# A change to a kernel

A Trainium2 kernel in Tile for eight cores. Each change is traced through the code before it is run; then its result is given, and at the end why.

## The reference

~~~python
import math
import jax, jax.numpy as jnp
from jax import lax
import numpy as np
D_MODEL = 1024
BATCH = 1
SEQ = 1024
DEPTH = 2
N_A = DEPTH // 2
N_B = DEPTH - N_A
N_HEADS = 16
HEAD_DIM = D_MODEL // N_HEADS
CONV_W = 31
FFN_DIM = 2816
FFN_CONV_W = 3
PLE_DIM = 256
Q_BLOCK = 128
LN_EPS = 1e-5
DN_ALPHA = (2.0 * DEPTH) ** 0.25
DN_BETA = (8.0 * DEPTH) ** -0.25
kernel_name = "yoco_conformer_stickbreaking_hybrid"
def layer_norm(x, g, b):
    xf = x.astype(jnp.float32)
    mu = jnp.mean(xf, axis=-1, keepdims=True)
    var = jnp.mean(jnp.square(xf - mu), axis=-1, keepdims=True)
    y = (xf - mu) * lax.rsqrt(var + LN_EPS)
    return (y * g.astype(jnp.float32) + b.astype(jnp.float32)).astype(x.dtype)
def causal_dwconv(x, w, b):
    k = w.shape[0]
    y = lax.conv_general_dilated(
        x, w[:, None, :].astype(x.dtype), window_strides=(1,), padding=[(k - 1, 0)],
        dimension_numbers=("NWC", "WIO", "NWC"), feature_group_count=x.shape[-1])
    return y + b
def conformer_conv(x, pw1_w, pw1_b, dw_w, dw_b, ln_g, ln_b, pw2_w, pw2_b):
    h = x @ pw1_w + pw1_b
    a, g = jnp.split(h, 2, axis=-1)
    h = a * jax.nn.sigmoid(g)
    h = causal_dwconv(h, dw_w, dw_b)
    h = layer_norm(h, ln_g, ln_b)
    h = jax.nn.silu(h)
    return h @ pw2_w + pw2_b
def stick_breaking_attention(q, k, v):
    b, s, h, dh = q.shape
    nb = s // Q_BLOCK
    scale = 1.0 / math.sqrt(dh)
    kh = jnp.transpose(k, (0, 2, 1, 3))
    vh = jnp.transpose(v, (0, 2, 1, 3))
    qb = jnp.transpose(q.reshape(b, nb, Q_BLOCK, h, dh), (1, 0, 3, 2, 4))
    t0s = jnp.arange(nb, dtype=jnp.int32) * Q_BLOCK
    ts = jnp.arange(s, dtype=jnp.int32)
    def block(args):
        qblk, t0 = args
        z = jnp.einsum('bhqd,bhkd->bhqk', qblk, kh).astype(jnp.float32) * scale
        tq = t0 + jnp.arange(Q_BLOCK, dtype=jnp.int32)
        mask = ts[None, :] < tq[:, None]
        log_1m = jnp.where(mask, jax.nn.log_sigmoid(-z), 0.0)
        rev = lax.cumsum(log_1m, axis=3, reverse=True)
        log_a = jax.nn.log_sigmoid(z) + (rev - log_1m)
        a = jnp.where(mask, jnp.exp(log_a), 0.0)
        return jnp.einsum('bhqk,bhkd->bhqd', a.astype(vh.dtype), vh)
    out = lax.map(block, (qb, t0s))
    return jnp.transpose(out, (1, 0, 3, 2, 4)).reshape(b, s, h * dh)
def conv_gated_ffn(x, w_up, w_gate, conv_w, conv_b, w_down):
    u = x @ w_up
    g = causal_dwconv(x @ w_gate, conv_w, conv_b)
    return (jax.nn.silu(g) * u) @ w_down
def setup_float32(seed: int = 0) -> dict:
    key = jax.random.key(0)
    ks = jax.random.split(key, 32)
    D, F = D_MODEL, FFN_DIM
    def nrm(k, shape, scale):
        return jax.random.normal(k, shape, jnp.float32) * scale
    return {
        "x": nrm(ks[0], (BATCH, SEQ, D), 1.0),
        "p": nrm(ks[1], (DEPTH, BATCH, SEQ, PLE_DIM), 1.0),
        "a_pw1_w": nrm(ks[2], (N_A, D, 2 * D), D ** -0.5),
        "a_pw1_b": nrm(ks[3], (N_A, 2 * D), 0.02),
        "a_dw_w": nrm(ks[4], (N_A, CONV_W, D), CONV_W ** -0.5),
        "a_dw_b": nrm(ks[5], (N_A, D), 0.02),
        "a_ln_g": 1.0 + nrm(ks[6], (N_A, D), 0.02),
        "a_ln_b": nrm(ks[7], (N_A, D), 0.02),
        "a_pw2_w": nrm(ks[8], (N_A, D, D), D ** -0.5 * DN_BETA),
        "a_pw2_b": nrm(ks[9], (N_A, D), 0.02),
        "b_wq": nrm(ks[10], (N_B, D, D), D ** -0.5),
        "kv_wk": nrm(ks[11], (D, D), D ** -0.5),
        "kv_wv": nrm(ks[12], (D, D), D ** -0.5 * DN_BETA),
        "b_wo": nrm(ks[13], (N_B, D, D), D ** -0.5 * DN_BETA),
        "ln_mix_g": 1.0 + nrm(ks[14], (DEPTH, D), 0.02),
        "ln_mix_b": nrm(ks[15], (DEPTH, D), 0.02),
        "ffn_w_up": nrm(ks[16], (DEPTH, D, F), D ** -0.5),
        "ffn_w_gate": nrm(ks[17], (DEPTH, D, F), D ** -0.5),
        "ffn_conv_w": nrm(ks[18], (DEPTH, FFN_CONV_W, F), FFN_CONV_W ** -0.5),
        "ffn_conv_b": nrm(ks[19], (DEPTH, F), 0.02),
        "ffn_w_down": nrm(ks[20], (DEPTH, F, D), F ** -0.5 * DN_BETA),
        "ple_w_gate": nrm(ks[21], (DEPTH, D, D), D ** -0.5),
        "ple_w_proj": nrm(ks[22], (DEPTH, PLE_DIM, D), PLE_DIM ** -0.5 * DN_BETA),
        "ln_ffn_g": 1.0 + nrm(ks[23], (DEPTH, D), 0.02),
        "ln_ffn_b": nrm(ks[24], (DEPTH, D), 0.02),
    }
def reference_float32(x, p, a_pw1_w, a_pw1_b, a_dw_w, a_dw_b, a_ln_g, a_ln_b, a_pw2_w, a_pw2_b,
              b_wq, kv_wk, kv_wv, b_wo, ln_mix_g, ln_mix_b,
              ffn_w_up, ffn_w_gate, ffn_conv_w, ffn_conv_b, ffn_w_down,
              ple_w_gate, ple_w_proj, ln_ffn_g, ln_ffn_b):
    b, s, d = x.shape
    k_shared = None
    v_shared = None
    for i in range(DEPTH):
        if i < N_A:
            mix = conformer_conv(x, a_pw1_w[i], a_pw1_b[i], a_dw_w[i], a_dw_b[i],
                                 a_ln_g[i], a_ln_b[i], a_pw2_w[i], a_pw2_b[i])
        else:
            j = i - N_A
            if k_shared is None:
                k_shared = (x @ kv_wk).reshape(b, s, N_HEADS, HEAD_DIM)
                v_shared = (x @ kv_wv).reshape(b, s, N_HEADS, HEAD_DIM)
            q = (x @ b_wq[j]).reshape(b, s, N_HEADS, HEAD_DIM)
            mix = stick_breaking_attention(q, k_shared, v_shared) @ b_wo[j]
        x = layer_norm(DN_ALPHA * x + mix, ln_mix_g[i], ln_mix_b[i])
        ffn = conv_gated_ffn(x, ffn_w_up[i], ffn_w_gate[i], ffn_conv_w[i], ffn_conv_b[i], ffn_w_down[i])
        ple = jax.nn.sigmoid(x @ ple_w_gate[i]) * (p[i] @ ple_w_proj[i])
        x = layer_norm(DN_ALPHA * x + ffn + ple, ln_ffn_g[i], ln_ffn_b[i])
    return x
_drawn_inputs = setup_float32
def setup_float32(seed=0):
    import zlib
    import numpy as np
    out = dict(_drawn_inputs(seed))
    spreads = {}
    factors = {'a_pw1_b': 8.0,
     'a_dw_b': 6.757,
     'a_ln_g': 62.629,
     'a_ln_b': 66.828,
     'a_pw2_b': 23.549,
     'ffn_conv_b': 8.0}
    for name, (base, spread) in spreads.items():
        noise = np.random.default_rng([zlib.crc32(name.encode()), seed]).standard_normal(out[name].shape)
        drawn = base * np.exp(spread * noise) if base else spread * noise
        out[name] = __import__('jax').numpy.asarray(drawn.astype(out[name].dtype))
    for name, factor in factors.items():
        out[name] = (out[name] * factor).astype(out[name].dtype)
    return out
def setup_inputs():
    return {k: jnp.asarray(v).astype(jnp.bfloat16) for k, v in setup_float32(0).items()}
def reference(**inputs):
    out = reference_float32(**{k: v.astype(jnp.float32) for k, v in inputs.items()})
    return jax.tree.map(lambda v: v.astype(jnp.bfloat16), out)
~~~

## The kernel

This version passes the check below. Parts that the changes do not touch are left out, as marked.

~~~python
import numpy as np
import ml_dtypes
import concourse.bass as bass
from concourse import mybir
BF = mybir.dt.bfloat16
F32 = mybir.dt.float32
F16 = mybir.dt.float16
ACTF = mybir.ActivationFunctionType
OP = mybir.AluOpType
ALPHA = float((2.0 * 2) ** 0.25)
EPS = 1e-5
MASKV = -60000.0
D = 1024
TAPS = 31
FS = 352
# ... lines 16 to 29 left out
def _constants():
    i = np.arange(128)
    ident = np.eye(128)
# ... lines 33 to 36 left out
    cb = np.concatenate([ident, negl, negone, mask, mean], axis=1).astype(np.float32)
    pair = 0.5 * (i[:, None] % 64 == i[None, :] % 64)
    meanf = np.full((128, 128), 1.0 / D)
    neghalf = np.full((128, 64), -0.5)
    eps = np.concatenate([np.zeros((128, 1)), np.full((128, 1), EPS / 128)], axis=1)
    cf = np.concatenate([pair, meanf, neghalf, eps, np.ones((128, 128))], axis=1).astype(np.float32)
    return cb.astype(ml_dtypes.bfloat16), cf
def kernel(tc, ins, outs):
    nc = tc.nc
    G8 = [list(range(8))]
    out = outs[0]
    cb_np, cf_np = _constants()
    cb_d = nc.inline_tensor(cb_np, name="cst_b")
# ... lines 50 to 62 stand in the diff
        def sm(name):
# ... lines 64 to 70 stand in the diff
            else:
                t = U.tile([128, 2, D], BF, name=f"xtok{h}{q}", offset=q * 4096)
            o = h * 512 + q * 256
            nc.sync.dma_start(out=t[:], in_=ins["x"][0, o:o + 256, :].rearrange("(a p) d -> p a d", p=128))
# ... lines 75 to 80 stand in the diff
        for s in (1, 0):
# ... lines 82 to 96 stand in the diff
        maskt = cb[:, 3, :]
        meanw = cb[:, 4, :]
        pairf = cf[:, 0:128]
        meanf = cf[:, 128:256]
        neghalf = cf[:, 256:320]
        epsf = cf[:, 320:322]
        onesf = cf[:, 322:450]
        x0T = []
        def load_xT(h):
            xT = P.tile([128, 8, 512], BF, name=f"x0T{h}", tag=f"XA{h}")
            for q in range(2):
                ps = big(f"xtr{h}{q}")
                psb = ps[:].bitcast(BF).rearrange("p a b -> p (a b)").rearrange("p (a k t) -> p k a t", a=2, k=8)
                for a in range(2):
                    for k in range(8):
                        nc.tensor.transpose(psb[:, k, a, :], x_tok[h, q][:, a, k * 128:(k + 1) * 128], ident)
                dst = xT[:, :, q * 256:(q + 1) * 256].rearrange("p k (a t) -> p k a t", a=2)
                nc.vector.tensor_copy(dst[:, :, 0, :], psb[:, :, 0, :])
# ... lines 115 to 139 stand in the diff
        for k in range(PT):
            nc.vector.tensor_scalar(diag[:, k, :], ident, vT[:, k:k + 1], None, OP.mult)
        HGO = 8192 + PT * 256
        hg = U2.tile([128, 32 + 1024], BF, name="hg", offset=HGO)
        nc.vector.memset(hg[:, 0:32], 0.0)
        SGO = HGO + 2112
        def glu(h):
            ps = big(f"glu{h}")
            for s in (1, 0):
                for k in range(8):
                    nc.tensor.matmul(ps[:, s, :], pw1[:, k, s, :], x0T[h][:, k, :], start=(k == 0), stop=(k == 7))
            sg = U2.tile([128, 512], BF, name=f"sg{h}", tag="sg", offset=SGO)
            nc.scalar.activation(sg[:], ps[:, 1, :], ACTF.Sigmoid, bias=bg)
            nc.vector.scalar_tensor_tensor(
                hg[:, 32 + 512 * h:32 + 512 * h + 512], ps[:, 0, :], ba, sg[:], op0=OP.add, op1=OP.mult
# ... lines 155 to 157 left out
        hsend = []
        for h in range(2):
            t = P.tile([128, 3, 512], BF, name=f"hsend{h}")
            nc.gpsimd.memset(t[96:128, 2, :], 0.0)
# ... lines 162 to 167 stand in the diff
                out=vrow2[r0:r0 + 6, 0:MW[m]],
                in_=ins["ffn_conv_w"].rearrange("l k f -> (l k) f")[:, m * 128:m * 128 + MW[m]],
# ... lines 170 to 177 stand in the diff
                out=pw2b[nh * 64:nh * 64 + 64, :], in_=ins["a_pw2_b"][0, nh * 512:nh * 512 + 512].partition_broadcast(64)
            )
        xres = []
        for h in range(2):
            t = U.tile([128, 512], BF, name=f"xres{h}", offset=31744 + 1024 * h)
            for nh in range(2):
                nc.sync.dma_start(
                    out=t[nh * 64:nh * 64 + 64, :],
                    in_=ins["x"][0, bass.ds(pid_sp * 64 + h * 512, 64), nh * 512:nh * 512 + 512],
                )
            xres.append(t)
        bc = {}
        def load_bc(nm):
            t = P.tile([128, 2, 512], BF, name=f"bc_{nm}")
            for nh in range(2):
                nc.sync.dma_start(
# ... lines 194 to 219 stand in the diff
        load_bc("ln_mix_b")
        ptok = U.tile([128, 2, 256], BF, name="ptok", offset=33792)
        for h in range(2):
            nc.sync.dma_start(
# ... lines 224 to 237 stand in the diff
            nc.gpsimd.tensor_scalar(t[:], xres[h][:], ALPHA, None, OP.mult)
            nc.gpsimd.tensor_tensor(t[:], t[:], pw2b[:], OP.add)
            r0.append(t)
        convps = {}
        def conv_dve(h):
            acc = U2.tile([128, 512], F32, name=f"acc{h}", tag="acc", bufs=2, offset=0)
            for k in range(PT, TAPS):
                o = 512 * h + k + 2
                if k == PT:
                    nc.vector.tensor_scalar(acc[:], hg[:, o:o + 512], vT[:, k:k + 1], dwb, OP.mult, OP.add)
# ... lines 248 to 252 left out
        def conv_pe(h, k0, k1):
            if k0 == 0:
                convps[h] = sm(f"dw{h}")
            for k in range(k0, k1):
                o = 512 * h + k + 2
                nc.tensor.matmul(convps[h][:], diag[:, k, :], hg[:, o:o + 512], start=(k == 0), stop=(k == PT - 1))
        def conv_fin(h, acc):
            hc = P.tile([128, 512], BF, name=f"hc{h}", tag=f"asend{h}")
            nc.vector.tensor_tensor(hc[:], acc[:], convps[h][:], OP.add)
# ... lines 262 to 300 stand in the diff
            nc.vector.bn_stats(st[:], y[:])
            mv = P.tile([128, 2], F32, name=f"mv{nm}", tag="mv", bufs=2)
            nc.vector.bn_aggr(mv[:], st[:])
            yield
            pp = sm(f"pp{nm}")
            nc.tensor.matmul(pp[:, 0:2], onesf, epsf, start=True, stop=False)
            nc.tensor.matmul(pp[:, 0:2], pairf, mv[:], start=False, stop=True)
            pv = P.tile([128, 2], F32, name=f"pv{nm}", tag="pv", bufs=2)
            nc.vector.tensor_copy(pv[:], pp[:, 0:2])
            dm = P.tile([128, 1], F32, name=f"dm{nm}", tag="dm", bufs=2)
            nc.vector.tensor_tensor(dm[:], mv[:, 0:1], pv[:, 0:1], OP.subtract)
            v = P.tile([128, 1], F32, name=f"v{nm}", tag="v", bufs=2)
            vi = nc.vector.scalar_tensor_tensor(v[:], dm[:], dm[:], pv[:, 1:2], op0=OP.mult, op1=OP.add)
            rs = P.tile([128, 1], F32, name=f"rs{nm}", tag="rs", bufs=2)
            nc.gpsimd.tensor_tensor(rs[:], v[:], neghalf[:, 0:1], OP.pow)
            yg = P.tile([128, 512], F32, name=f"yg{nm}", tag="yg", bufs=2)
            with tc.issue_after(vi.ins):
                nc.vector.scalar_tensor_tensor(yg[:], y[:], pv[:, 0:1], bc[gname][:, l, :], op0=OP.subtract, op1=OP.mult)
            xo = P.tile([128, 512], BF, name=f"xo{nm}", tag="xo", bufs=4)
            for q in range(2):
                nc.vector.scalar_tensor_tensor(
# ... lines 322 to 328 stand in the diff
            for f in range(4):
                nc.tensor.transpose(psb[:, f].rearrange("p a t -> p (a t)"), xo[:, f * 128:(f + 1) * 128], ident)
            xt = P.tile([128, 8, 64], BF, name=f"xt{nm}", tag=f"xt{h}", bufs=2)
            dst = xt[:].rearrange("p (a f) t -> p f a t", a=2)
            nc.vector.tensor_copy(dst, psb)
            return xt
        def allgather(cc, sem, dst, src):
            inc = cc.remote_dma_broadcast_einops(dst[:], src[:], remote_sem=sem, repeat="R p k t -> S p k (R t)")
            cc.wait_inc(sem, inc, acquire=[dst[:]])
        def a2a(cc, sem, dst, src):
            inc = cc.remote_dma_broadcast_einops(
                dst[:], src[:], remote_sem=sem, rearrange="R p (S t) -> S p R t", sizes={"t": 64}
            )
            cc.wait_inc(sem, inc, acquire=[dst[:]])
# ... lines 343 to 351 stand in the diff
            nc.scalar.copy(Gt[0:M, m, c0:c0 + 512], ps[0:M, 0, :])
            t0 = U2.tile([128, 512], BF, name=f"t0_{l}{h}{m}", tag="t0", bufs=2, offset=6400)
            nc.vector.tensor_scalar(t0[0:M], Gt[0:M, m, c0 - 2:c0 + 510], cw(l, 0, m), cbias(l, m), OP.mult, OP.add)
            t1 = U2.tile([128, 512], BF, name=f"t1_{l}{h}{m}", tag="t1", bufs=2, offset=6400 + 2048)
            nc.vector.scalar_tensor_tensor(
                t1[0:M], Gt[0:M, m, c0 - 1:c0 + 511], cw(l, 1, m), t0[0:M], op0=OP.mult, op1=OP.add
            )
            t2 = U2.tile([128, 512], BF, name=f"t2_{l}{h}{m}", tag="t2", bufs=2, offset=6400 + 4096)
            nc.vector.scalar_tensor_tensor(
                t2[0:M], Gt[0:M, m, c0:c0 + 512], cw(l, 2, m), t1[0:M], op0=OP.mult, op1=OP.add
            )
# ... lines 363 to 368 stand in the diff
            return Gt
        def a2a_h(cc, sem, HT, h):
            inc = cc.remote_dma_broadcast_einops(
                HT[:].rearrange("p r m t -> p (r m) t"), hsend[h][:], remote_sem=sem,
                rearrange="R p m (S t) -> S p (R m) t", sizes={"t": 64},
            )
            cc.wait_inc(sem, inc, acquire=[HT[:]])
        pT = P.tile([128, 2, 2, 128], BF, name="pT")
        def make_pT():
            for l in range(2):
                ps = sm(f"pT{l}")
                psb = ps[:].bitcast(BF)[:, 0:256].rearrange("p (k t) -> p k t", k=2)
                for k in range(2):
                    nc.tensor.transpose(psb[:, k, :], ptok[:, l, k * 128:(k + 1) * 128], ident)
                nc.vector.tensor_copy(pT[:, l], psb)
        def ple_r(l, h, xt, xo, plg, plp):
# ... lines 385 to 398 stand in the diff
                dnps[h] = big(f"dn{l}{h}")
            ps = dnps[h]
            for R in range(R0, R1):
                for m in range(3):
                    M = MW[m]
                    for nh in range(2):
                        nc.tensor.matmul(
                            ps[nh * 64:nh * 64 + 64, 0, :], HT[0:M, R, m, :], wd[R][0:M, m, nh * 512:nh * 512 + 512],
                            start=(R == 0 and m == 0), stop=(R == 7 and m == 2), skip_group_check=True,
                        )
# ... lines 409 to 412 left out
        def mix_out(l, h, lhs, w, resid):
            ps = big(f"mx{l}{h}")
            tok_mm(ps[:, 0, :], lhs, lambda k: w[:, k, :], 8)
            return add_res(f"m{l}{h}", resid, ps)
        xT, xo, r, ln, y = {}, {}, {}, {}, {}
        C1 = [P.tile([128, 8, 64], BF, name=f"C1{h}", tag=f"C{h}") for h in range(2)]
        X1 = [P.tile([128, 8, 512], BF, name=f"X1{h}", tag=f"XB{h}") for h in range(2)]
        with tc.collective(replica_groups=G8, shared_outs=[t[:] for t in C1 + X1], sems=4) as cc:
            s = cc.sems
            acc = conv_dve(0)
            conv_pe(0, 0, PT)
# ... lines 424 to 458 stand in the diff
            s = cc.sems
            ffn_m(0, 0, 1, X1[0], wug, Gt)
            ffn_m(0, 0, 2, X1[0], wug, Gt)
            a2a_h(cc, s[0], HT[0], 0)
# ... lines 463 to 480 stand in the diff
            uo = [0]
            def ut(shape, dt, name):
                n = int(np.prod(shape[1:])) * mybir.dt.size(dt)
                t = U.tile(shape, dt, name=name, offset=uo[0])
                uo[0] += (n + 63) // 64 * 64
                return t
            QT = ut([128, 1024], BF, "QT")
# ... lines 488 to 494 left out
            def qk(h):
                ps = big(f"qk{h}")
                for i in range(2):
# ... lines 498 to 501 left out
                    else:
                        nc.vector.tensor_copy(KT[:, 512 * h:512 * h + 512], ps[:, 1, :])
                    yield
            def vv(h):
                ps = sm(f"v{h}")
                for j in range(4):
                    for k in range(8):
                        nc.tensor.matmul(
                            ps[:, j * 128:(j + 1) * 128], X2[h][:, k, j * 128:(j + 1) * 128], wqkv[:, k, 2, :],
                            start=(k == 0), stop=(k == 7),
                        )
# ... lines 513 to 523 stand in the diff
        with tc.collective(replica_groups=G8, shared_outs=[t[:] for t in C2 + X3], sems=4) as cc:
            s = cc.sems
            def attn_sp(h):
# ... lines 527 to 529 left out
                def z_step(J):
                    c0 = max(0, 128 * J - 512 * h)
                    z = big(f"z{h}{J}")
                    for e in range(2):
                        nc.tensor.matmul(
                            z[:, e, c0:512], KT[e * 64:e * 64 + 64, J * 128:(J + 1) * 128],
                            QT[e * 64:e * 64 + 64, 512 * h + c0:512 * h + 512], start=True, stop=False,
                            skip_group_check=True,
# ... lines 538 to 544 left out
                def n_step(J):
                    c0 = max(0, 128 * J - 512 * h)
                    N = 512 - c0
                    diagb = 128 * J >= 512 * h
                    cs = c0 + 128 if diagb else c0
                    z, sp = zs[J], sps[J]
                    Sp = S[0]
                    for e in range(2):
                        nc.tensor.matmul(z[:, e, c0:512], negl, sp[:, e, c0:512], start=False, stop=Sp is None, skip_group_check=True)
                    if Sp is not None:
                        for e in range(2):
                            nc.tensor.matmul(z[:, e, cs:512], negone, Sp[:, e, cs:512], start=False, stop=True, skip_group_check=True)
                    if J > 0:
                        Sn = U.tile([128, 2, 512], BF, name=f"S{h}{J}", tag="S", bufs=2, offset=SB)
                        if Sp is None:
                            nc.vector.tensor_copy(Sn[:, :, c0:512], sp[:, :, c0:512])
                        else:
                            if diagb:
                                nc.vector.tensor_copy(Sn[:, :, c0:cs], sp[:, :, c0:cs])
                            nc.vector.tensor_tensor(Sn[:, :, cs:512], Sp[:, :, cs:512], sp[:, :, cs:512], OP.add)
                        S[0] = Sn
                    if h == 0:
# ... lines 567 to 580 stand in the diff
                nj = 4 * (h + 1)
                av = sm(f"av{h}")
                for J in range(nj):
                    c0 = max(0, 128 * J - 512 * h)
                    a = U.tile([128, 2, 512], BF, name=f"a{h}{J}", tag="a", bufs=3, offset=AB)
                    nc.scalar.activation(a[:, :, c0:512], Ws[h, J][:], ACTF.Exp)
                    for e in range(2):
                        nc.tensor.matmul(
                            av[e * 64:e * 64 + 64, c0:512], V[:, J, e * 64:e * 64 + 64], a[:, e, c0:512],
                            start=(J == 0), stop=(J == nj - 1), skip_group_check=True,
                        )
                    yield
                o = P.tile([128, 512], BF, name=f"at{h}", tag=f"asend{h}")
                nc.vector.tensor_copy(o[:], av[:])
                at[h] = o
            def drain(g, n=None):
                i = 0
                for _ in g:
                    i += 1
                    if i == n:
                        break
            def mix1(h):
                xa = P.tile([128, 512], F32, name=f"xm{h}", tag="xa", bufs=2)
                nc.gpsimd.tensor_scalar(xa[:], xo[h][:], ALPHA, None, OP.mult)
                y[h] = mix_out(1, h, lambda k: C2[h][:, k, :], wo, xa)
                ln[h] = tok_ln(f"c{h}", 1, y[h], "ln_mix_g", "ln_mix_b")
                next(ln[h])
            drain(attn_sp(0))
# ... lines 609 to 630 stand in the diff
            Gt = make_G(1)
# ... lines 632 to 638 stand in the diff
        HT = [P.tile([128, 8, 3, 64], BF, name=f"HT1{h}", tag=f"HT{h}") for h in range(2)]
        OUT = [P.tile([128, 8, 512], BF, name=f"OUT{h}", tag=f"XA{h}") for h in range(2)]
        with tc.collective(replica_groups=G8, shared_outs=[t[:] for t in HT + OUT], sems=4) as cc:
            s = cc.sems
            def finish(h):
                inc = cc.remote_dma_broadcast_einops(OUT[h][:], xo[h][:], remote_sem=s[2 + h], repeat="R p f -> S p R f")
                cc.wait_inc(s[2 + h], inc, acquire=[OUT[h][:]])
                for nh in range(2):
                    nc.sync.dma_start(
                        out=out[0, h * 512:(h + 1) * 512, nh * 512:(nh + 1) * 512].rearrange("(r t) f -> t r f", t=64),
# ... lines 649 to 655 stand in the diff
            down_mm(1, 0, HT[0], wd, 0, 8)
# ... lines 657 to 668 stand in the diff
~~~

## The check

Each version is built for the chip and then run in the instruction-level simulator with its race detector on. The run must end, and the outputs must be finite and agree with the reference within bounds. A version can fail by a data race, a semaphore race, a deadlock, NaN or inf, wrong values, a read of memory that it has not written, or a refusal by the build. The simulator fills memory that was never written with NaN and refuses most reads of bytes that still belong to an earlier tile. Tile gives a tile its slot at its first write; tiles of one tag take their slots in the order in which the code first writes them, while other ready work may be reordered; a deadlock over slots is found when the kernel is built.

## Change 1, to the kernel above

~~~diff
--- before.py
+++ after.py
@@ -50,13 +50,13 @@
     cf_d = nc.inline_tensor(cf_np, name="cst_f")
     pid_sp = nc.sync.partition_id()
     pid_pl = nc.gpsimd.partition_id()
-    PE, ACT = mybir.EngineType.PE, mybir.EngineType.Activation
+    PE, ACT, SP = mybir.EngineType.PE, mybir.EngineType.Activation, mybir.EngineType.SP
     with (
         tc.sbuf_pool(name="P", bufs=1) as P,
         tc.sbuf_pool(name="U", bufs=1) as U,
         tc.sbuf_pool(name="U2", bufs=1) as U2,
         tc.psum_pool(name="PS", bufs=1) as PS,
-        tc.manual_schedule(engines={PE, ACT}),
+        tc.manual_schedule(engines={PE, ACT, SP}),
     ):
         def big(name):
             return PS.tile([128, 2, 512], F32, name=name, tag="big", bufs=3)
@@ -64,7 +64,19 @@
             return PS.tile([128, 512], F32, name=name, tag="sm", bufs=2)
         cb = P.tile([128, 5, 128], BF, name="cb")
         cf = P.tile([128, 450], F32, name="cf")
-        nc.scalar.dma_start(out=cb[:, 0, :], in_=cb_d[:, 0:128])
+        nc.sync.dma_start(out=cb[:, 0, :], in_=cb_d[:, 0:128])
+        def sync_dep(ins, on):
+            tc.add_manual_dep(
+                ins.ins, on.ins.name, mybir.DependencyInfo(mybir.DependencyClass.Sync, mybir.DependencyReason.DATA)
+            )
+        bulk = []
+        def load(out_ap, in_ap, after=None):
+            d = nc.sync.dma_start(out=out_ap, in_=in_ap)
+            if after is not None:
+                sync_dep(d, after)
+            if len(bulk) >= 3:
+                sync_dep(d, bulk[-3])
+            bulk.append(d)
         def load_xtok(h, q):
             if h == 0:
                 t = U2.tile([128, 2, D], BF, name=f"xtok{h}{q}", offset=q * 4096)
@@ -75,6 +87,13 @@
             return t
         x_tok = {}
         x_tok[0, 0] = load_xtok(0, 0)
+        vrow = P.tile([128, 128], BF, name="vrow")
+        nc.vector.memset(vrow[:], 0.0)
+        nc.sync.dma_start(out=vrow[0:31, :], in_=ins["a_dw_w"][0])
+        nc.sync.dma_start(out=vrow[31:32, :], in_=ins["a_dw_b"][:, :])
+        nc.sync.dma_start(
+            out=vrow[32:34, :], in_=ins["a_pw1_b"][0].rearrange("(s n) -> s n", s=2)[:, bass.ds(pid_sp * 128, 128)]
+        )
         pw1 = U.tile([128, 8, 2, 128], BF, name="pw1", offset=36864)
         pw1src = ins["a_pw1_w"][0].rearrange("(k p) (s n) -> p k s n", p=128, s=2)
         x_tok[0, 1] = load_xtok(0, 1)
@@ -82,15 +101,6 @@
             nc.sync.dma_start(out=pw1[:, :, s, :], in_=pw1src[:, :, s, bass.ds(pid_sp * 128, 128)])
         x_tok[1, 0] = load_xtok(1, 0)
         x_tok[1, 1] = load_xtok(1, 1)
-        vrow = P.tile([128, 128], BF, name="vrow")
-        nc.vector.memset(vrow[:], 0.0)
-        nc.gpsimd.dma_start(out=vrow[0:31, :], in_=ins["a_dw_w"][0])
-        nc.gpsimd.dma_start(out=vrow[31:32, :], in_=ins["a_dw_b"][:, :])
-        nc.gpsimd.dma_start(
-            out=vrow[32:34, :], in_=ins["a_pw1_b"][0].rearrange("(s n) -> s n", s=2)[:, bass.ds(pid_pl * 128, 128)]
-        )
-        nc.gpsimd.dma_start(out=vrow[34:42, :], in_=ins["a_ln_g"][0].rearrange("(k p) -> k p", p=128))
-        nc.gpsimd.dma_start(out=vrow[42:50, :], in_=ins["a_ln_b"][0].rearrange("(k p) -> k p", p=128))
         ident = cb[:, 0, :]
         negl = cb[:, 1, :]
         negone = cb[:, 2, :]
@@ -115,25 +125,23 @@
                 nc.scalar.copy(dst[:, :, 1, :], psb[:, :, 1, :])
             x0T.append(xT)
         load_xT(0)
-        nc.scalar.dma_start(out=cb[:, 1:5, :].rearrange("p a b -> p (a b)"), in_=cb_d[:, 128:640])
-        nc.scalar.dma_start(out=cf[:], in_=cf_d[:, :])
         vT = P.tile([128, 80], F32, name="vT")
         def vtrans(rows, c0, n):
             ps = sm(f"vps{c0}")
             psb = ps[:].bitcast(BF)
             nc.tensor.transpose(psb[:, 0:128], rows[:], ident)
             nc.vector.tensor_copy(vT[:, c0:c0 + n], psb[:, 0:n])
-        vtrans(vrow, 0, 50)
+        vtrans(vrow, 0, 34)
         dwb = vT[:, 31:32]
         ba = vT[:, 32:33]
         bg = vT[:, 33:34]
-        lngT = vT[:, 34:42]
-        lnbT = vT[:, 42:50]
+        lngT = vT[:, 58:66]
+        lnbT = vT[:, 66:74]
         def cw(l, k, m):
-            c = 50 + m * 6 + l * 3 + k
+            c = 34 + m * 6 + l * 3 + k
             return vT[0:MW[m], c:c + 1]
         def cbias(l, m):
-            c = 68 + m * 2 + l
+            c = 52 + m * 2 + l
             return vT[0:MW[m], c:c + 1]
         PT = 24
         diag = U2.tile([128, PT, 128], BF, name="diag", offset=8192)
@@ -162,6 +170,8 @@
             hsend.append(t)
         vrow2 = P.tile([128, 128], BF, name="vrow2")
         nc.vector.memset(vrow2[:], 0.0)
+        nc.gpsimd.dma_start(out=vrow2[24:32, :], in_=ins["a_ln_g"][0].rearrange("(k p) -> k p", p=128))
+        nc.gpsimd.dma_start(out=vrow2[32:40, :], in_=ins["a_ln_b"][0].rearrange("(k p) -> k p", p=128))
         for m in range(3):
             r0 = m * 6
             nc.gpsimd.dma_start(
@@ -170,8 +180,15 @@
             )
             r1 = 18 + m * 2
             nc.gpsimd.dma_start(out=vrow2[r1:r1 + 2, 0:MW[m]], in_=ins["ffn_conv_b"][:, m * 128:m * 128 + MW[m]])
-        pw2 = P.tile([128, 8, D], BF, name="pw2", tag="wsq")
-        nc.sync.dma_start(out=pw2[:], in_=ins["a_pw2_w"][0].rearrange("(k p) n -> p k n", p=128))
+        def load_sq(name, src, tag, after=None):
+            t = P.tile([128, 8, D], BF, name=name, tag=tag)
+            v = src.rearrange("(k p) n -> p k n", p=128)
+            for q in range(4):
+                load(t[:, 2 * q:2 * q + 2, :], v[:, 2 * q:2 * q + 2, :], after if q == 0 else None)
+            return t
+        pw2 = load_sq("pw2", ins["a_pw2_w"][0], "wsq")
+        nc.sync.dma_start(out=cb[:, 1:5, :].rearrange("p a b -> p (a b)"), in_=cb_d[:, 128:640])
+        nc.sync.dma_start(out=cf[:], in_=cf_d[:, :])
         pw2b = U.tile([128, 512], BF, name="pw2b", offset=30720)
         for nh in range(2):
             nc.sync.dma_start(
@@ -194,26 +211,28 @@
                     out=t[nh * 64:nh * 64 + 64], in_=ins[nm][:, nh * 512:nh * 512 + 512].partition_broadcast(64)
                 )
             bc[nm] = t
-        def load_ug(l):
+        def load_ug(l, after=None):
             t = P.tile([128, 8, 2, FS], BF, name=f"wug{l}", tag="wug")
-            nc.sync.dma_start(out=t[:, :, 0, :], in_=ins["ffn_w_gate"][l].rearrange("(k p) f -> p k f", p=128))
-            nc.sync.dma_start(out=t[:, :, 1, :], in_=ins["ffn_w_up"][l].rearrange("(k p) f -> p k f", p=128))
+            for i, nm in enumerate(("ffn_w_gate", "ffn_w_up")):
+                v = ins[nm][l].rearrange("(k p) f -> p k f", p=128)
+                for q in range(2):
+                    load(t[:, 4 * q:4 * q + 4, i, :], v[:, 4 * q:4 * q + 4, :], after if i + q == 0 else None)
             return t
-        def load_ple(l):
-            g = P.tile([128, 8, D], BF, name=f"plg{l}", tag="plg")
-            nc.sync.dma_start(out=g[:], in_=ins["ple_w_gate"][l].rearrange("(k p) n -> p k n", p=128))
+        def load_ple(l, after=None):
+            g = load_sq(f"plg{l}", ins["ple_w_gate"][l], "plg", after)
             pj = P.tile([128, 2, D], BF, name=f"plp{l}", tag="plp")
-            nc.sync.dma_start(out=pj[:], in_=ins["ple_w_proj"][l].rearrange("(k p) n -> p k n", p=128))
+            load(pj[:], ins["ple_w_proj"][l].rearrange("(k p) n -> p k n", p=128))
             return g, pj
-        def load_wd(l, rs):
+        def load_wd(l, rs, after=None):
             ts = []
             for R in rs:
                 t = U.tile([128, 3, D], BF, name=f"wd{l}_{R}", offset=R * 6144)
                 base = R * FS
-                nc.sync.dma_start(
-                    out=t[:, 0:2, :], in_=ins["ffn_w_down"][l, base:base + 256, :].rearrange("(m p) n -> p m n", p=128)
+                load(
+                    t[:, 0:2, :], ins["ffn_w_down"][l, base:base + 256, :].rearrange("(m p) n -> p m n", p=128),
+                    after if R == rs[0] else None,
                 )
-                nc.sync.dma_start(out=t[0:96, 2, :], in_=ins["ffn_w_down"][l, base + 256:base + FS, :])
+                load(t[0:96, 2, :], ins["ffn_w_down"][l, base + 256:base + FS, :])
                 ts.append(t)
             return ts
         load_bc("ln_mix_g")
@@ -224,14 +243,6 @@
                 out=ptok[h * 64:h * 64 + 64],
                 in_=ins["p"][:, 0, bass.ds(pid_sp * 64 + h * 512, 64), :].rearrange("l t f -> t l f"),
             )
-        plg, plp = load_ple(0)
-        wug = load_ug(0)
-        load_bc("ln_ffn_g")
-        load_bc("ln_ffn_b")
-        wd = load_wd(0, range(5))
-        wqkv = P.tile([128, 8, 3, 128], BF, name="wqkv")
-        for i, src in enumerate((ins["b_wq"][0], ins["kv_wk"], ins["kv_wv"])):
-            nc.sync.dma_start(out=wqkv[:, :, i, :], in_=src.rearrange("(k p) n -> p k n", p=128))
         r0 = []
         for h in range(2):
             t = P.tile([128, 512], F32, name=f"r0{h}", tag="r", bufs=2)
@@ -262,39 +273,47 @@
             return hc
         def cln_stats(h, src):
             pm = sm(f"cm{h}")
+            ev = None
             for k in range(8):
-                nc.tensor.matmul(pm[:, 0:64], meanw, src[:, k, :], start=(k == 0), stop=(k == 7))
+                i = nc.tensor.matmul(pm[:, 0:64], meanw, src[:, k, :], start=(k == 0), stop=(k == 7))
+                ev = ev or i
+            for k in range(8):
+                nc.tensor.matmul(pm[0:64, 64:65], src[:, k, :], meanw[:, 0:1], start=(k == 0), stop=(k == 7), skip_group_check=True)
             sq = U.tile([128, 8, 64], F32, name=f"csq{h}", tag="csq", offset=46080)
             nc.scalar.activation(sq[:], src[:], ACTF.Square)
             for k in range(8):
-                nc.tensor.matmul(pm[:, 64:128], meanf, sq[:, k, :], start=(k == 0), stop=(k == 7), skip_group_check=True)
+                nc.tensor.matmul(pm[0:64, 65:66], sq[:, k, :], meanf[:, 0:1], start=(k == 0), stop=(k == 7), skip_group_check=True)
             mu = P.tile([128, 64], F32, name=f"cmu{h}", tag="cmu")
             nc.vector.tensor_copy(mu[:], pm[:, 0:64])
+            pv = P.tile([64, 2], F32, name=f"cpv{h}", tag="cpv")
+            nc.vector.tensor_copy(pv[:], pm[0:64, 64:66])
+            v = P.tile([64, 1], F32, name=f"cvv{h}", tag="cvv")
+            nc.vector.scalar_tensor_tensor(v[:], pv[:, 0:1], pv[:, 0:1], pv[:, 1:2], op0=OP.mult, op1=OP.subtract)
+            vi = nc.vector.tensor_scalar(v[:], v[:], -1.0, EPS, OP.mult, OP.add)
+            rs = P.tile([64, 1], F32, name=f"crs{h}", tag="crs")
+            nc.gpsimd.tensor_tensor(rs[:], v[:], neghalf[0:64, 0:1], OP.pow)
+            dg = P.tile([64, 64], F32, name=f"cdg{h}", tag="cdg")
+            nc.vector.tensor_scalar(dg[:], ident[0:64, 0:64], rs[:], None, OP.mult)
             xc = U.tile([128, 8, 64], BF, name=f"cxc{h}", tag="cxc", bufs=2, offset=40960)
             nc.vector.tensor_tensor(xc[:], src[:], mu[:].unsqueeze(1).to_broadcast([128, 8, 64]), OP.subtract)
-            m2 = P.tile([128, 64], F32, name=f"cm2{h}", tag="cm2")
-            nc.vector.tensor_tensor(m2[:], mu[:], mu[:], OP.mult)
-            v = P.tile([128, 64], F32, name=f"cvv{h}", tag="cvv")
-            nc.vector.scalar_tensor_tensor(v[:], pm[:, 64:128], EPS, m2[:], op0=OP.add, op1=OP.subtract)
-            rs = P.tile([128, 64], F32, name=f"crs{h}", tag="crs")
-            nc.gpsimd.tensor_tensor(rs[:], v[:], neghalf, OP.pow)
-            return xc, rs
-        def cln_apply(h, xc, rs):
+            yield ev
+            nc.tensor.matmul(pm[:, 128:192], onesf[0:64, :], dg[:], start=True, stop=True, skip_group_check=True)
             xr = U.tile([128, 8, 64], BF, name=f"cxr{h}", tag="cxr", bufs=1, offset=43008)
             sl = U.tile([128, 8, 64], BF, name=f"csl{h}", tag="csl", bufs=2, offset=44032)
             for q in range(2):
                 nc.vector.tensor_tensor(
-                    xr[:, q * 4:q * 4 + 4], xc[:, q * 4:q * 4 + 4], rs[:].unsqueeze(1).to_broadcast([128, 4, 64]), OP.mult
+                    xr[:, q * 4:q * 4 + 4], xc[:, q * 4:q * 4 + 4],
+                    pm[:, 128:192].unsqueeze(1).to_broadcast([128, 4, 64]), OP.mult,
                 )
             for k in range(8):
                 nc.scalar.activation(sl[:, k, :], xr[:, k, :], ACTF.Silu, scale=lngT[:, k:k + 1], bias=lnbT[:, k:k + 1])
-            return sl
+            yield sl
         def tok_mm(ps, lhs, rhs, nk, start=True, stop=True):
             for k in range(nk):
                 for nh in range(2):
                     nc.tensor.matmul(
                         ps[nh * 64:nh * 64 + 64, :], lhs(k), rhs(k)[:, nh * 512:nh * 512 + 512],
-                        start=(start and k == 0), stop=(stop and k == nk - 1),
+                        start=(start and k == 0), stop=(stop and k == nk - 1), skip_group_check=True,
                     )
         def tok_ln(nm, l, y, gname, bname):
             st = P.tile([128, 6], F32, name=f"st{nm}", tag="st", bufs=2)
@@ -322,7 +341,9 @@
                     xo[:, q * 256:q * 256 + 256], yg[:, q * 256:q * 256 + 256], rs[:],
                     bc[bname][:, l, q * 256:q * 256 + 256], op0=OP.mult, op1=OP.add,
                 )
-            yield xo
+            xos[nm] = xo
+            yield
+        xos = {}
         def to_T(nm, xo, h):
             ps = sm(f"tr{nm}")
             psb = ps[:].bitcast(BF)[:, 0:512].rearrange("p (f a t) -> p f a t", f=4, a=2)
@@ -343,9 +364,10 @@
         def ffn_m(l, h, m, XT, wug, Gt):
             M = MW[m]
             ps = big(f"ug{l}{h}{m}")
+            ev = None
             for s in range(2):
                 for k in range(8):
-                    nc.tensor.matmul(
+                    ev = nc.tensor.matmul(
                         ps[0:M, s, :], wug[:, k, s, m * 128:m * 128 + M], XT[:, k, :], start=(k == 0), stop=(k == 7)
                     )
             c0 = 2 + 512 * h
@@ -363,6 +385,7 @@
             s_ = U2.tile([128, 512], BF, name=f"s_{l}{h}{m}", tag="s_", bufs=2, offset=6400 + 6144)
             nc.scalar.activation(s_[0:M], t2[0:M], ACTF.Silu)
             nc.vector.tensor_tensor(hsend[h][0:M, m, :], s_[0:M], ps[0:M, 1, :], OP.mult)
+            return ev
         def make_G(l):
             Gt = U2.tile([128, 3, 1028], BF, name=f"G{l}", offset=0)
             nc.vector.memset(Gt[:, :, 0:2], 0.0)
@@ -385,14 +408,17 @@
             xa = P.tile([128, 512], F32, name=f"xa{l}{h}", tag="xa", bufs=2)
             nc.gpsimd.tensor_scalar(xa[:], xo[:], ALPHA, None, OP.mult)
             ps = big(f"ple{l}{h}")
-            tok_mm(ps[:, 0, :], lambda k: xt[:, k, :], lambda k: plg[:, k, :], 8)
             tok_mm(ps[:, 1, :], lambda k: pT[:, l, k, h * 64:h * 64 + 64], lambda k: plp[:, k, :], 2)
+            tok_mm(ps[:, 0, :], lambda k: xt[:, k, :], lambda k: plg[:, k, :], 3, stop=False)
+            yield
+            tok_mm(ps[:, 0, :], lambda k: xt[:, k + 3, :], lambda k: plg[:, k + 3, :], 5, start=False)
             th = P.tile([128, 512], F32, name=f"th{l}{h}", tag="th")
             nc.scalar.activation(th[:], ps[:, 0, :], ACTF.Tanh, scale=0.5)
             nc.vector.scalar_tensor_tensor(th[:], th[:], 1.0, ps[:, 1, :], op0=OP.add, op1=OP.mult)
-            r = P.tile([128, 512], F32, name=f"r{l}{h}", tag="r", bufs=2)
-            nc.vector.scalar_tensor_tensor(r[:], th[:], 0.5, xa[:], op0=OP.mult, op1=OP.add)
-            return r
+            rr = P.tile([128, 512], F32, name=f"r{l}{h}", tag="r", bufs=2)
+            nc.vector.scalar_tensor_tensor(rr[:], th[:], 0.5, xa[:], op0=OP.mult, op1=OP.add)
+            r[h] = rr
+            yield
         dnps = {}
         def down_mm(l, h, HT, wd, R0, R1):
             if R0 == 0:
@@ -424,35 +450,48 @@
             hc = conv_fin(0, acc)
             a2a(cc, s[0], C1[0], hc)
             glu(1)
+            vtrans(vrow2, 34, 40)
             acc = conv_dve(1)
-            conv_pe(1, 0, 14)
-            xc0, rs0 = cln_stats(0, C1[0])
-            sl0 = cln_apply(0, xc0, rs0)
-            conv_pe(1, 14, PT)
+            conv_pe(1, 0, 6)
+            gc = cln_stats(0, C1[0])
+            ev = next(gc)
+            plg, plp = load_ple(0, after=ev)
+            conv_pe(1, 6, 18)
+            sl0 = next(gc)
+            conv_pe(1, 18, PT)
             hc = conv_fin(1, acc)
             a2a(cc, s[1], C1[1], hc)
             y[0] = mix_out(0, 0, lambda k: sl0[:, k, :], pw2, r0[0])
             ln[0] = tok_ln("a0", 0, y[0], "ln_mix_g", "ln_mix_b")
             next(ln[0])
             make_pT()
-            vtrans(vrow2, 50, 24)
-            xo[0] = next(ln[0])
-            xc1, rs1 = cln_stats(1, C1[1])
+            gc = cln_stats(1, C1[1])
+            ev = next(gc)
+            wug = load_ug(0, after=ev)
+            load_bc("ln_ffn_g")
+            load_bc("ln_ffn_b")
+            next(ln[0])
+            xo[0] = xos["a0"]
+            sl1 = next(gc)
             xT[0] = to_T("a0", xo[0], 0)
             allgather(cc, s[2], X1[0], xT[0])
-            sl1 = cln_apply(1, xc1, rs1)
-            r[0] = ple_r(0, 0, xT[0], xo[0], plg, plp)
             y[1] = mix_out(0, 1, lambda k: sl1[:, k, :], pw2, r0[1])
-            wd = wd + load_wd(0, range(5, 8))
-            wo = P.tile([128, 8, D], BF, name="wo", tag="wsq")
-            nc.sync.dma_start(out=wo[:], in_=ins["b_wo"][0].rearrange("(k p) n -> p k n", p=128))
             ln[1] = tok_ln("a1", 0, y[1], "ln_mix_g", "ln_mix_b")
             next(ln[1])
+            gp = ple_r(0, 0, xT[0], xo[0], plg, plp)
+            next(gp)
+            next(ln[1])
+            xo[1] = xos["a1"]
+            next(gp)
             Gt = make_G(0)
-            ffn_m(0, 0, 0, X1[0], wug, Gt)
-            xo[1] = next(ln[1])
+            ev = ffn_m(0, 0, 0, X1[0], wug, Gt)
             xT[1] = to_T("a1", xo[1], 1)
             allgather(cc, s[3], X1[1], xT[1])
+            wd = load_wd(0, range(8), after=ev)
+            wqkv = P.tile([128, 8, 3, 128], BF, name="wqkv")
+            for i, src in enumerate((ins["b_wq"][0], ins["kv_wk"], ins["kv_wv"])):
+                load(wqkv[:, :, i, :], src.rearrange("(k p) n -> p k n", p=128))
+            wo = load_sq("wo", ins["b_wo"][0], "wsq")
         HT = [P.tile([128, 8, 3, 64], BF, name=f"HT0{h}", tag=f"HT{h}") for h in range(2)]
         X2 = [P.tile([128, 8, 512], BF, name=f"X2{h}", tag=f"XA{h}") for h in range(2)]
         with tc.collective(replica_groups=G8, shared_outs=[t[:] for t in HT + X2], sems=4) as cc:
@@ -463,18 +502,19 @@
             for m in range(3):
                 ffn_m(0, 1, m, X1[1], wug, Gt)
             a2a_h(cc, s[1], HT[1], 1)
-            wug = load_ug(1)
             down_mm(0, 0, HT[0], wd, 0, 8)
             y[0] = add_res("b0", r[0], dnps[0])
             ln[0] = tok_ln("b0", 0, y[0], "ln_ffn_g", "ln_ffn_b")
             next(ln[0])
-            r[1] = ple_r(0, 1, xT[1], xo[1], plg, plp)
-            plg, plp = load_ple(1)
-            xo[0] = next(ln[0])
-            down_mm(0, 1, HT[1], wd, 0, 4)
+            gp = ple_r(0, 1, xT[1], xo[1], plg, plp)
+            next(gp)
+            next(ln[0])
+            xo[0] = xos["b0"]
+            next(gp)
+            down_mm(0, 1, HT[1], wd, 0, 2)
             xT[0] = to_T("b0", xo[0], 0)
             allgather(cc, s[2], X2[0], xT[0])
-            down_mm(0, 1, HT[1], wd, 4, 8)
+            down_mm(0, 1, HT[1], wd, 2, 8)
             y[1] = add_res("b1", r[1], dnps[1])
             ln[1] = tok_ln("b1", 0, y[1], "ln_ffn_g", "ln_ffn_b")
             next(ln[1])
@@ -513,11 +553,12 @@
                 nc.vector.tensor_copy(V[:, 4 * h:4 * h + 4, :].rearrange("p a b -> p (a b)"), ps[:])
             g0 = qk(0)
             next(g0)
-            xo[1] = next(ln[1])
+            next(ln[1])
+            xo[1] = xos["b1"]
             next(g0)
+            vv(0)
             xT[1] = to_T("b1", xo[1], 1)
             allgather(cc, s[3], X2[1], xT[1])
-            vv(0)
         C2 = [P.tile([128, 8, 64], BF, name=f"C2{h}", tag=f"C{h}") for h in range(2)]
         X3 = [P.tile([128, 8, 512], BF, name=f"X3{h}", tag=f"XB{h}") for h in range(2)]
         Ws = {}
@@ -567,14 +608,16 @@
                         W = U.tile([128, 2, N], F16, name=f"W{h}{J}", offset=WB0 + 512 * (3 - J) * (4 - J) // 2)
                     else:
                         W = U.tile([128, 2, N], F16, name=f"W{h}{J}", offset=WB + J * 2048)
-                    nc.vector.tensor_copy(W[:], z[:, :, c0:512])
+                    nc.vector.tensor_copy(W[:, 0, :], z[:, 0, c0:512])
                     Ws[h, J] = W
+                    return lambda: nc.scalar.copy(W[:, 1, :], z[:, 1, c0:512])
                 z_step(nj - 1)
                 z_step(nj - 2)
                 for J in range(nj - 1, -1, -1):
-                    n_step(J)
+                    late = n_step(J)
                     if J >= 2:
                         z_step(J - 2)
+                    late()
                     yield
             at = {}
             def attn_av(h):
@@ -609,22 +652,28 @@
             g1 = qk(1)
             next(g1)
             next(g1)
-            ga = attn_av(0)
-            drain(ga)
+            drain(attn_av(0))
             a2a(cc, s[0], C2[0], at[0])
             vv(1)
+            ev = nc.vector.tensor_copy(P.tile([128, 1], F32, name="mark")[:], QT[:, 1023:1024])
+            wug = load_ug(1, after=ev)
+            plg, plp = load_ple(1)
             gs = attn_sp(1)
-            drain(gs, 3)
+            drain(gs, 2)
             mix1(0)
-            drain(gs, 2)
-            xo[0] = next(ln[0])
+            drain(gs, 1)
+            next(ln[0])
+            xo[0] = xos["c0"]
             drain(gs, 2)
             xT[0] = to_T("c0", xo[0], 0)
             allgather(cc, s[2], X3[0], xT[0])
             drain(gs)
             ga = attn_av(1)
-            drain(ga, 4)
-            r[0] = ple_r(1, 0, xT[0], xo[0], plg, plp)
+            drain(ga, 3)
+            gp = ple_r(1, 0, xT[0], xo[0], plg, plp)
+            next(gp)
+            drain(ga, 2)
+            next(gp)
             drain(ga)
             a2a(cc, s[1], C2[1], at[1])
             wd = load_wd(1, range(8))
@@ -632,7 +681,8 @@
             ffn_m(1, 0, 0, X3[0], wug, Gt)
             mix1(1)
             ffn_m(1, 0, 1, X3[0], wug, Gt)
-            xo[1] = next(ln[1])
+            next(ln[1])
+            xo[1] = xos["c1"]
             ffn_m(1, 0, 2, X3[0], wug, Gt)
             xT[1] = to_T("c1", xo[1], 1)
             allgather(cc, s[3], X3[1], xT[1])
@@ -649,7 +699,9 @@
                         in_=OUT[h][nh * 64:nh * 64 + 64],
                     )
             a2a_h(cc, s[0], HT[0], 0)
-            r[1] = ple_r(1, 1, xT[1], xo[1], plg, plp)
+            gp = ple_r(1, 1, xT[1], xo[1], plg, plp)
+            next(gp)
+            next(gp)
             for m in range(3):
                 ffn_m(1, 1, m, X3[1], wug, Gt)
             a2a_h(cc, s[1], HT[1], 1)
@@ -657,12 +709,14 @@
             y[0] = add_res("d0", r[0], dnps[0])
             ln[0] = tok_ln("d0", 1, y[0], "ln_ffn_g", "ln_ffn_b")
             next(ln[0])
-            down_mm(1, 1, HT[1], wd, 0, 3)
-            xo[0] = next(ln[0])
+            down_mm(1, 1, HT[1], wd, 0, 2)
+            next(ln[0])
+            xo[0] = xos["d0"]
             finish(0)
-            down_mm(1, 1, HT[1], wd, 3, 8)
+            down_mm(1, 1, HT[1], wd, 2, 8)
             y[1] = add_res("d1", r[1], dnps[1])
             ln[1] = tok_ln("d1", 1, y[1], "ln_ffn_g", "ln_ffn_b")
             next(ln[1])
-            xo[1] = next(ln[1])
+            next(ln[1])
+            xo[1] = xos["d1"]
             finish(1)
~~~

### Trace

1. Hunks in order.
 - SP joins `manual_schedule`. `cb[:, 0, :]` moves to SP; `sync_dep` and `load` add a list `bulk`.
 - `vrow` moves to SP and loses the two LN rows.
 - `cb[:, 1:5]` and `cf` move after `pw2` on SP.
 - `vT` columns are renumbered; LN rows go to `vrow2` rows 24 to 39.
 - `load_sq`, `load_ug` and the gate of `load_ple` split their DMAs; these helpers and `load_wd` go through `load` and take `after`.
 - `cln_stats` and `cln_apply` become one generator, with token-major variance and PSUM columns 64, 65 and 128:192.
 - `tok_ln` stores into `xos`; `ple_r` becomes a generator that stores into `r[h]`.
 - `ffn_m` returns its last matmul; the collectives are reordered; loads of `wd`, `wqkv`, `wo`, `wug` and `plg` move.
 - `n_step` splits the `W` copy over VectorE and ScalarE, the latter delayed as `late()`.
 - Attention interleave counts change; a `mark` tile gates the layer-1 loads.

2. Column map. `vtrans(vrow2, 34, 40)` fills vT 34..73, inside 80. Row `m*6 + l*3 + k` lands at 34 + that, as `cw` says. Bias row 18+2m+l lands at 52+2m+l, as `cbias` says. Gain rows 24..31 land at 58..65 and bias rows 32..39 at 66..73, matching `lngT` and `lnbT`. `vrow` now feeds 34 columns: taps 0..30, `dwb` 31, `ba` 32, `bg` 33. The transpose of `vrow2` comes before `cln_stats(0)` and before every `cw` user, and the memset plus the DMAs write all that is read. Closes.

3. Late constants. Does anything read `cf` or `cb[:, 1:5]` before their loads stand in program order? `load_xT`, `diag` and `vtrans` use `ident`, which is `cb[:, 0, :]`. `meanw`, `meanf`, `neghalf`, `onesf` and `epsf` are first read in `cln_stats` and `tok_ln`, both later. Tile orders the reads after the DMA. Closes.

4. SP in program order: can an SP wait name something that needs a later SP entry? `load_ple(0, after=ev)` waits for the first matmul of `cln_stats(0)`, which needs `C1[0]`, hence `hc` for half 0, `x0T`, `pw1` and `vT`, all loaded earlier on SP, and `meanw`, also earlier. `load_ug(0, after=ev)` waits for `C1[1]`, which needs `glu(1)` and the convolution, nothing later on SP. `load_bc("ln_ffn_g")` behind it is first needed by `tok_ln("b0")`. `bc["ln_mix_g"]`, needed by `a0`, stands before both. `wd` waits for `ffn_m(0, 0, 0)`, which needs `X1[0]` and `wug`, both prior. Each `bulk[-3]` is an older DMA. Every edge points backwards in code order.

5. The dependency call. `tc.add_manual_dep(ins.ins, on.ins.name, ...)` puts the waiting DMA first and the older instruction second, and omits the reason text. Whether that text may be omitted is not settled by the printed lines. `issue_after` describes its edge as going to the earlier instruction from the later one, so the direction agrees.

6. `wd` and the U pool. Eight tiles at `R * 6144` span 0..49151, over `x_tok[1, 0]` (0), `x_tok[1, 1]` (4096), `pw2b` (30720), `xres`, `ptok`, `pw1` (36864), `cxc` (40960), `cxr` (43008), `csl` (44032) and `csq` (46080). Their last users are `load_xT(1)`, `r0`, `make_pT`, `glu(1)`, `cln_stats(1)` and `mix_out(0, 1)`, all above the new `load_wd(0, range(8), ...)`. `wo` takes `wsq` after `pw2`, last read in `mix_out(0, 1)`, also above. `wug1` takes its slot after `ffn_m(0, 1, 2)`, and `plg1` after `ple_r(0, 1)`. Closes.

7. `cln_stats` arithmetic. `pm[0:64, 64:65]` is src^T times a column of 1/D, the mean per token; column 65 is the mean square. `v = mean*mean - msq`, then `-v + EPS`, giving var + eps. Then the power -0.5. `dg` is diag(rs), 64 by 64, and `onesf[0:64, :]`^T times `dg` puts rs[t] on all 128 partitions. `xr` multiplies xc by it. Values agree with the layer norm.

8. The same bank holds four groups. Does a later `start=True` spoil an earlier one? By the Trainium skill's PSUM page, the first matmul of a group clears bits over the bank and the written quadrants, not data. The groups run one after another on PE, each closed before the next opens, in columns 0:64, 64, 65 and 128:192. None resumes. Data of 0:64 stays for `mu`. VectorE reads of that bank against the PE write of 128:192 are serialised by Tile's bank tracker. Operands: bf16 with bf16, fp32 with fp32; `xr` has a single PSUM input; the GpSimd power reads SBUF only. Legal.

9. `sm` has two slots. dw1 is held from `conv_pe(1, 0, 6)` to `conv_fin(1)`, and cm0 takes the other; no `sm` tile is first written until `sl0` is made. Then pT0, pT1, cm1 (held), pp a0 and tr a0. pp a0 takes the slot pT left; tr a0 comes after `sl1 = next(gc)`, the last reader of cm1. av1 holds one slot while `ple_r(1, 0)` uses only `big`. No blockage.

10. Generators. `cln_stats` yields twice and is advanced twice. `ple_r` yields twice and is advanced twice at each call. `tok_mm` with 3 then 5 covers k = 0..2 and, through `k + 3`, 3..7; start is set only at k = 0 and stop only at the final k. The projection sits in the other bank. `r[h] = rr` names the outer dict, made before the first call. `xos` keys a0, a1, b0, b1, c0, c1, d0, d1 equal the `nm` values given, and each is read after the second `next`.

11. `late()` and the `big` slots, the sharpest place. For h = 1: z7, z6, then n7, z5, `late` of 7; n6, z4, `late` of 6. ACT runs in order, so the softplus part of `z_step(J - 2)` stands before `late` of J (those ACT lines are left out). Could z(J-2) need the slot `late` of J frees? At trip J the live tiles are z(J) and z(J-1); z(J+1) was freed by `late` of J+1, earlier on ACT. So the third slot is obtainable.

12. With `mix1(0)` after two yields: z5 and z4 live, and mx10 takes the third. Next n5, z3, `late` of 5: z3 needs a slot while z5 is held. mx10 is released by `add_res`, earlier in the code. A strictly rotating assignment would give z3 the slot of z5 and lock; but slots are taken from a free pool, and mx10's is free once its reader ends. Last trips J = 1, 0 call no `z_step`. Closes under the free pool.

13. Race in the split copy? VectorE reads z's bank e = 0 and ScalarE bank e = 1; each is one 2 KiB bank, so no collision. They write different halves of `W`, and `attn_av` reads all of `W` after both. `z`, `W` and `c0` are locals of that call, so the lambda sees the right ones. ScalarE writes fp16 to SBUF, not PSUM.

14. Remaining. `mark` reads QT column 1023, filled by `qk(1)` above it (the QT line itself is left out). `vv(0)` reads `X2[0]` and `wqkv`, nothing of half 1, so moving it before `to_T("b1")` is harmless. `down_mm` splits 0:2 and 2:8 cover R 0..7 once. Drain counts 2+1+2+rest, and 3+2+rest, exhaust eight trips. `load_wd(1)` waits for attention, and only the output DMAs follow it on SP. P gains the small tiles `cpv`, `cdg` and `mark`, while `cm2` goes and `cvv` and `crs` shrink.

15. Weighing. No step ended in a fault. The riskiest new access is the delayed ScalarE copy of `z[:, 1, c0:512]` behind the next `z_step`; three `big` slots and `late()` before each `yield` close it, leaving dependence on the free-pool slot choice. A smaller doubt is the omitted reason argument. The forecast is a pass.

Verdict before the run: it passes the check (chance of passing: 77 in 100).

### Result

The version passed the check.

## Why change 1 passed

A near version gave wrong values:

~~~text
AssertionError: relative error 1.324289e+00 > 2e-2
assert 1.3242886397666584 < 0.02
~~~

From that version to this one:

~~~diff
--- before.py
+++ after.py
@@ -102,6 +102,4 @@
         x_tok[1, 0] = load_xtok(1, 0)
         x_tok[1, 1] = load_xtok(1, 1)
-        nc.sync.dma_start(out=vrow[34:42, :], in_=ins["a_ln_g"][0].rearrange("(k p) -> k p", p=128))
-        nc.sync.dma_start(out=vrow[42:50, :], in_=ins["a_ln_b"][0].rearrange("(k p) -> k p", p=128))
         ident = cb[:, 0, :]
         negl = cb[:, 1, :]
@@ -138,11 +136,11 @@
         ba = vT[:, 32:33]
         bg = vT[:, 33:34]
-        lngT = vT[:, 34:42]
-        lnbT = vT[:, 42:50]
+        lngT = vT[:, 58:66]
+        lnbT = vT[:, 66:74]
         def cw(l, k, m):
-            c = 50 + m * 6 + l * 3 + k
+            c = 34 + m * 6 + l * 3 + k
             return vT[0:MW[m], c:c + 1]
         def cbias(l, m):
-            c = 68 + m * 2 + l
+            c = 52 + m * 2 + l
             return vT[0:MW[m], c:c + 1]
         PT = 24
@@ -173,4 +171,6 @@
         vrow2 = P.tile([128, 128], BF, name="vrow2")
         nc.vector.memset(vrow2[:], 0.0)
+        nc.gpsimd.dma_start(out=vrow2[24:32, :], in_=ins["a_ln_g"][0].rearrange("(k p) -> k p", p=128))
+        nc.gpsimd.dma_start(out=vrow2[32:40, :], in_=ins["a_ln_b"][0].rearrange("(k p) -> k p", p=128))
         for m in range(3):
             r0 = m * 6
@@ -451,6 +451,5 @@
             a2a(cc, s[0], C1[0], hc)
             glu(1)
-            vtrans(vrow, 34, 16)
-            vtrans(vrow2, 50, 24)
+            vtrans(vrow2, 34, 40)
             acc = conv_dve(1)
             conv_pe(1, 0, 6)
~~~

The place where this change could most easily have gone wrong without any fault report is the move of the LayerNorm gain and bias into `vT`. The deciding rule comes from the code: `vtrans` transposes the whole row tile, then runs `nc.vector.tensor_copy(vT[:, c0:c0 + n], psb[:, 0:n])`. Its source always starts at row 0, and `c0` moves only the destination.

Here `vtrans(vrow2, 34, 40)` sends row r of `vrow2` to column 34 + r. Gain rows 24..31 land in 58..65 and bias rows 32..39 in 66..73, exactly where `lngT` and `lnbT` read. The filter columns 34..57 agree with `cw` and `cbias` too.

The near version kept gain and bias in `vrow` rows 34..49 and called `vtrans(vrow, 34, 16)`. That copies rows 0..15, which are depthwise taps, into columns 34..49. `lngT` then held taps 0..7 and `lnbT` taps 8..15. Every byte was written and ordered, so neither a race nor an unwritten read was there to report. The Silu got finite wrong scales and biases, and the message is accordingly a relative error of 1.324289 against 2e-2. The real gains and biases had been enlarged by 62.629 and 66.828, so their loss is large.

On a chip. No chip run of this version is shown, and a pass in the simulator leaves that open.

The trace in hindsight. The forecast was right. Step 2 decided it: its map, 34 plus the row, gives gains 58..65, biases 66..73 and a last column of 73, all of which recount correctly. It did not quote the `psb[:, 0:n]` copy on which the map rests. Step 15 ranked the delayed `z` copy as riskiest, but the near version failed in the column map.

The build and run settle step 5's doubt over the omitted reason argument and step 12's free-pool slot choice for this kernel in the simulator. Steps 11 and 14 rested partly on left-out lines, the softplus part of `z_step` and the `QT` write, and said so.

To carry over. When packed parameter rows are split over several transposes, check whether the helper's offset moves its source as well as its destination, and follow each row to the column that its reader names.
